# A change to a kernel

A Trainium2 kernel in raw Bass. Each change is traced through the code before it is run; then its result is given, and at the end why.

## The inputs

From the reference program:

~~~python
D_MODEL = 1024
BATCH = 1
SEQ = 256
DEPTH = 2
HEAD_DIM = 64
LRU_WIDTH = D_MODEL // 2
LRU_BLOCKS = LRU_WIDTH // HEAD_DIM
SB_HEADS = D_MODEL // 256
FOX_HEADS = D_MODEL // 256
SB_WIDTH = SB_HEADS * HEAD_DIM
FOX_WIDTH = FOX_HEADS * HEAD_DIM
D_MIX = LRU_WIDTH + SB_WIDTH + FOX_WIDTH
CONV_WIDTH = 4
LRU_C = 8.0
D_FF = 2816
Q_BLOCK = 128
N_SUB = 3
EPS = 1e-6
SPLIT_SIZES = (LRU_WIDTH, LRU_WIDTH,
               SB_WIDTH, SB_WIDTH, SB_WIDTH,
               FOX_WIDTH, FOX_WIDTH, FOX_WIDTH,
               FOX_HEADS)
N_IN = sum(SPLIT_SIZES)
SPLIT_POINTS = tuple(int(v) for v in np.cumsum(SPLIT_SIZES)[:-1])
CHUNK = 64
NEG_INF = -1e30
N_MIXERS = 4
GROUP_W = D_MODEL // N_MIXERS
D_MIX_2 = N_MIXERS * GROUP_W
POOL_WINDOWS = (2, 4, 8, 16)
N_POOL_GROUPS = len(POOL_WINDOWS)
POOL_GROUP = GROUP_W // N_POOL_GROUPS
CA_HEADS = GROUP_W // HEAD_DIM
CA_LEFT_CHUNKS = 8
CA_MAX_REL = 256
CA_REL_SIZE = CHUNK + CA_MAX_REL
SA_HEADS = GROUP_W // HEAD_DIM
def setup_inputs(seed=0):
    out = dict(first_inputs(seed))
    for name, value in second_inputs(seed + 1).items():
        if name != "x":
            out[name + "_2"] = value
    return out
def setup_inputs(seed=0):
    import zlib
    import numpy as np
    out = dict(_drawn_inputs(seed))
    spreads = {}
    factors = {'b_rgate': 8.0,
     'b_igate': 8.0,
     'g_mix_2': 3.311,
     'pool_scale_2': 4.66,
     'ca_rel_2': 2.877,
     'mla_g_cq_2': 8.0,
     'mla_g_ckv_2': 7.61,
     'g_group_2': 4.321,
     'g_ffn_2': 4.576}
    for name, (base, spread) in spreads.items():
        noise = np.random.default_rng([zlib.crc32(name.encode()), seed]).standard_normal(out[name].shape)
        drawn = base * np.exp(spread * noise) if base else spread * noise
        out[name] = jnp.asarray(drawn.astype(out[name].dtype))
    for name, factor in factors.items():
        out[name] = (out[name] * factor).astype(out[name].dtype)
    return out
~~~

## The kernel

This version passes the check below. Parts that the changes do not touch are left out, as marked.

~~~python
from contextlib import ExitStack
import numpy as np
import concourse.bass as bass
from concourse import mybir
F32 = mybir.dt.float32
F32R = mybir.dt.float32r
ALU = mybir.AluOpType
ACT = mybir.ActivationFunctionType
AX = mybir.AxisListType
D = 1024
S = 256
# ... lines 12 to 18 stand in the diff
NSLOT = 4
NSPLIT = 4
# ... lines 21 to 23 left out
def columns(spec):
    at, out = 0, {}
    for name, n in spec:
# ... lines 27 to 37 stand in the diff
                 (f"bi{_l}", 4), (f"gmix{_l}", 8), (f"gqk{_l}", 2), (f"bf{_l}", 1),
                 (f"bmod{_l}", 48), (f"g2mix{_l}", 8), (f"gcq{_l}", 2), (f"gckv{_l}", 1),
                 (f"ggroup{_l}", 8), (f"gffn{_l}", 8), (f"wf{_l}", 32)]
VEC, NVEC = columns(VEC_SPEC)
SUBS = [("ffn", 0, 0), ("mix1", 0, 1), ("ffn", 0, 2), ("ffn", 1, 0), ("mix1", 1, 1), ("ffn", 1, 2),
        ("mix2", 0, 0), ("ffn", 0, 1), ("mix2", 1, 0), ("ffn", 1, 1)]
# ... lines 44 to 50 stand in the diff
TR0 = {1: 0, 4: 3, 6: 6, 8: 15}
MIX_AT = {1: 0, 4: 1, 6: 2, 8: 3}
PROJ0 = {1: 0, 4: 10, 6: 20, 8: 30}
ROUNDS = {"mix1": ((0, 1, 2, 3), (6, 7, 4, 5)), "mix2": ((6, 7, 0, 1, 4, 5), (2, 3))}
OTILES = {"mix1": ((6, 0), (6, 1), (4, 0), (4, 1)), "mix2": ((6, 0), (0, 0), (6, 1), (0, 1), (4, 0), (4, 1), (2, 0), (2, 1))}
OUT0 = {1: 0, 4: 4, 6: 8, 8: 16}
ADA_AT = {"mix1": (3, 5, 8), "mix2": (1, 2, 3)}
def ada_halves(n, t):
# ... lines 59 to 65 stand in the diff
def build(nc, A):
    ctx = ExitStack()
    with ctx:
        def sb(name, shape, dtype=F32):
            return ctx.enter_context(nc.sbuf_tensor(name, shape, dtype))
        def sem(name):
            return ctx.enter_context(nc.semaphore(name))
        PS = ctx.enter_context(nc.psum_tensor("PS", [128, 8, 512], F32))
        ring = sb("ring", [128, NSLOT, SLOT])
        X = sb("X", [128, KD, S])
        HH = sb("HH", [128, KD, S + 2], F32R)
        HL = sb("HL", [128, KD, S + 2], F32R)
        WH = sb("WH", [128, NSPLIT, HALF], F32R)
        WL = sb("WL", [128, NSPLIT, HALF], F32R)
# ... lines 80 to 86 stand in the diff
        SM_ = sb("SMALL", [128, 188])
        R = sb("R", [128, S])
        CB = sb("CB", [128, 2, D])
# ... lines 90 to 97 stand in the diff
        s_t5, s_toe_sa, s_toe_ca, s_out = sem("s_t5"), sem("s_toe_sa"), sem("s_toe_ca"), sem("s_out")
        s_hi, s_lo, s_half = sem("s_hi"), sem("s_lo"), sem("s_half")
        s_cload, s_cb, s_mod, s_shift = sem("s_cload"), sem("s_cb"), sem("s_mod"), sem("s_shift")
        s_astep, s_dstep = sem("s_astep"), sem("s_dstep")
        s_xr, s_xg, s_xgl, s_fss, s_frs, s_fa, s_fd = (sem("s_" + k) for k in ("xr", "xg", "xgl", "fss", "frs", "fa", "fd"))
        s_xt, s_x0, s_sq, s_ss, s_r = sem("s_xt"), sem("s_x0"), sem("s_sq"), sem("s_ss"), sem("s_r")
        s_xn, s_hh, s_hl = sem("s_xn"), sem("s_hh"), sem("s_hl")
        s_ab, s_yh, s_yl, s_psum, s_free, s_early = (sem("s_" + k) for k in ("ab", "yh", "yl", "psum", "free", "early"))
# ... lines 106 to 112 stand in the diff
        s_atr, s_apt, s_apv = sem("s_atr"), sem("s_apt"), sem("s_apv")
        s_gnsq, s_gnss, s_gnr = sem("s_gnsq"), sem("s_gnss"), sem("s_gnr")
        s_gny, s_gnh, s_gnl = sem("s_gny"), sem("s_gnh"), sem("s_gnl")
        s_u, s_gate, s_gelusq, s_gelup, s_sig, s_lrut, s_lrue = (sem("s_" + k) for k in (
            "u", "gate", "gelusq", "gelup", "sig", "lrut", "lrue"))
        s_om, s_mult, s_ylru = sem("s_om"), sem("s_mult"), sem("s_ylru")
        s_wf, s_fabs, s_fln, s_F = sem("s_wf"), sem("s_fabs"), sem("s_fln"), sem("s_F")
        s_fxsq, s_fxss, s_fxr, s_fox = sem("s_fxsq"), sem("s_fxss"), sem("s_fxr"), sem("s_fox")
        s_z, s_zl, s_zs, s_cum, s_ze, s_spv, s_fsel = (sem("s_" + k) for k in ("z", "zl", "zs", "cum", "ze", "spv", "fsel"))
        s_tk, s_relu, s_wsum, s_sel = sem("s_tk"), sem("s_relu"), sem("s_wsum"), sem("s_sel")
        s_savt, s_sav, s_krp, s_gcq, s_msq, s_mss, s_mr, s_rq, s_mn, s_rope, s_qkr = (sem("s_" + k) for k in (
            "savt", "sav", "krp", "gcq", "msq", "mss", "mr", "rq", "mn", "rope", "qkr"))
        s_mq, s_mk, s_mv, s_mkv, s_mlamask, s_zcak = (sem("s_" + k) for k in ("mq", "mk", "mv", "mkv", "mlamask", "zcak"))
        s_t5mm, s_t5c, s_pmix, s_poolmm = (sem("s_" + k) for k in ("t5mm", "t5c", "pmix", "poolmm"))
        s_o, s_oss, s_od, s_ot, s_oh, s_ol = (sem("s_" + k) for k in ("o", "oss", "od", "ot", "oh", "ol"))
        s_op2, s_xp = sem("s_op2"), sem("s_xp")
        def const(name, n=None, rows=128):
            n = n or dict(CONST_SPEC)[name]
            return CN[0:rows, CONST[name]:CONST[name] + n]
        def vec(name, i=0, n=1):
            return VC[:, VEC[name] + i:VEC[name] + i + n]
        ident, ones, bd, ntri, partner, rev, causal, nones = (const(n) for n in (
            "ident", "ones", "bd", "ntri", "partner", "rev", "causal", "nones"))
        eps = const("eps")
        one = const("one")
        chunk_of = (const("chunk")[:, 128:256], const("chunk")[:, 0:256])
        def v3(ap, a):
            return ap.rearrange("p (a s) -> p a s", a=a)
        def pair(b):
# ... lines 142 to 173 left out
        class Scratch:
            at = 0
# ... lines 176 to 194 left out
        Scratch.at = max(Scratch.at, 2 * NF * S + 1536)
# ... lines 196 to 204 left out
        Scratch.at = SCR_N - 512
        JK = scr(256)
        DG = [scr(128) for _ in range(2)]
        Scratch.at = 0
# ... lines 209 to 218 left out
        IW = v3(scr(16), 2)
        iq_at = Scratch.at
# ... lines 221 to 227 stand in the diff
        ROT = scr(512)
        U2 = v3(ROT, 2)
        MV = v3(scr(512), 2)
        SKI = scr(256)
        Scratch.at = max(Scratch.at, 2 * NF * S + 1536)
# ... lines 233 to 242 left out
        XG = v3(SCR[:, 13000:15048], KD)
# ... lines 244 to 249 left out
        def softmax_of(t):
            return v3(P_SM[t], 4)
        def softmax2_of(a, t):
            n = 128 * (t + 1)
            return P2_SM[a % 2][:, 0:4 * n].rearrange("p (h k) -> p h k", h=4)
# ... lines 255 to 261 left out
        def ends_in(n, u):
            kt = depth_of(n)
# ... lines 264 to 281 left out
        def out_bank2(n, r, c):
            banks = out_banks(n, r)
# ... lines 284 to 291 left out
            return f"gmix{SUBS[n][1]}" if SUBS[n][0] == "mix1" else f"ggroup{SUBS[n][1]}"
        block = ctx.enter_context(nc.Block())
# ... lines 294 to 300 stand in the diff
                e.dma_start(CB[:, v, :], row).then_inc(s_cload, 16)
            spread_c(0)
            for p, (kind, i) in enumerate(loads):
# ... lines 304 to 309 left out
                if kind == "ada":
                    name, j = ada_source(i)
                    e.dma_start(ring[:, p % NSLOT, :], A[name][j]).then_inc(s_slot[p % NSLOT], 16)
# ... lines 313 to 315 left out
                if p == 2:
                    e.dma_start(x_rows, A["x"].rearrange("(t p) d -> p t d", p=128)).then_inc(s_xload, 16)
# ... lines 318 to 324 stand in the diff
                    e.dma_start(A["out"][128 * t:128 * t + 128, 512 * g:512 * g + 512],
# ... lines 326 to 328 left out
        def _(e):
            def toeplitz(dst, table, landed_sem):
                for c in range(4):
                    a, kt = 64 * (c % 2), c // 2
                    q0 = 64 * c - 128 * kt
                    src = bass.AP(tensor=table.tensor, offset=table.offset, ap=[[1, 64], [320, 4], [1, 256 - 64 * c]])
                    e.dma_start(dst[kt][a:a + 64, :, q0:], src).then_inc(landed_sem, 16)
# ... lines 336 to 338 left out
            for rows in (FQ[64:68, :, :], FK[96:100, :, :]):
                e.dma_start(rows.rearrange("p a s -> p (a s)"), A["onehead"]).then_inc(s_fsel, 16)
            def square_sums(m):
                for c in range(1, KD - 1):
# ... lines 343 to 345 left out
                    e.tensor_tensor(SQ[:, c, :], SQ[:, c - 1, :], SQ[:, c, :], ALU.add).then_inc(s_psum, 1)
            def softplus():
                z, x, s_, q_, p_ = SM_[:, 128:136], SM_[:, 136:144], SM_[:, 164:172], SM_[:, 172:180], SM_[:, 180:188]
                count = 0
                def step(ins):
                    nonlocal count
                    count += 1
                    ins.then_inc(s_pstep, 1)
                    e.wait_ge(s_pstep, count)
                def ts(out, a, c1, c2, op0, op1=None):
                    return e.tensor_scalar(out, a, c1, c2, op0) if op1 is None else e.tensor_scalar(out, a, c1, c2, op0, op1)
# ... lines 357 to 371 left out
                for l in range(2):
                    e.wait_ge(s_wfa, l + 1)
                    e.tensor_tensor(WFL[:, l, :], vec(f"wf{l}", 0, 32), WFH[:, l, :].bitcast(F32), ALU.subtract).then_inc(s_wfh, 1)
            softplus()
            for n, (kind, l, _) in enumerate(SUBS):
                if n > 0:
                    e.wait_ge(s_xn, 8 * n + 1)
                if kind == "mix1":
                    e.dma_start(SW1[:, :], A[f"gates{l}"]).then_inc(s_gates, 16)
                if kind == "mix2":
                    e.dma_start(SW2[:, 0:1536], A[f"mla{l}"]).then_inc(s_mlaw, 16)
                    e.dma_start(SW2[:, 1536:1792], A[f"poolw{l}"]).then_inc(s_poolw, 16)
                    row = A[f"pscale{l}"]
                    e.dma_start(PSR, bass.AP(tensor=row.tensor, offset=row.offset, ap=[[0, 128], [1, 256]])).then_inc(s_poolw, 16)
# ... lines 386 to 390 left out
                if n == 5:
                    for buf in (QH, KH, SAK, IK, PU, *TSA):
                        e.memset(buf, 0.0).then_inc(s_zero2, 1)
                    for buf in TCA:
                        e.memset(buf, -BIG).then_inc(s_zero2, 1)
                    e.wait_ge(s_zero2, 9)
                    for i, buf in enumerate((QH, KH)):
                        e.dma_start(buf[96:99, :, :].rearrange("p a s -> p (a s)"), A["mlamask"][i]).then_inc(s_mlamask, 16)
# ... lines 399 to 405 left out
        def _(e):
            def mm(out, lhsT, rhs, start=True, stop=True, skip=False):
                return e.matmul(out, lhsT, rhs, start=start, stop=stop, skip_group_check=skip)
            def cols(i, n, out, first):
                wh, wl = (v3(w, KD) for w in half_of(i))
# ... lines 411 to 432 left out
            def early(n, p, b):
                i = 2 * UNIT0[n] + p
                wh, wl = (v3(w, KD) for w in half_of(i))
# ... lines 436 to 470 left out
            def tokens(n, u, b, freed, between):
                e.wait_ge(s_proj, PROJ0[n] + freed)
                for i in range(2):
                    h = 2 * UNIT0[n] + 2 * u + i
                    wh, wl = (v3(w, 4) for w in half_of(h))
# ... lines 476 to 489 left out
            def turned_out(n, o):
                e.wait_ge(s_od, o + 1)
# ... lines 492 to 496 left out
            def out_round(n, r, between):
                ks, hr = ROUNDS[SUBS[n][0]][r], down_half(n) + r * len(ROUNDS[SUBS[n][0]][0])
                m8 = 8 * MIX_AT[n]
                for c in range(KD):
# ... lines 501 to 507 left out
                    for j, k in enumerate(ks):
                        i = len(ks) * c + j
                        h = hr + i // 8
                        wh, wl = (v3(w, KD) for w in half_of(h))
# ... lines 512 to 526 left out
                    for step in between.get(c, ()):
                        step()
            def turned_back(c):
                e.wait_ge(*((s_xg, c + 1) if c < KD - 1 else (s_xgl, 1)))
                for t in range(2):
                    last = e.transpose(PS[:, (6 if c < 4 else 0) + t, 128 * (c % 4):128 * (c % 4) + 128], XG[:, c, 128 * t:128 * t + 128], ident)
                if c % 4 == 3:
                    last.then_inc(s_xt, 1)
            def token_sums(c):
                e.wait_ge(s_sq, 8 * NSUB - 8 + c + 1)
                for t in range(2):
# ... lines 538 to 544 stand in the diff
                for i in range(KD * kt):
                    c, k, g = i // kt, i % kt, i % 8
                    h = h0 + i // 8
                    wh, wl = (v3(w, KD) for w in half_of(h))
                    if g == 0:
                        e.wait_ge(s_hi, h + 1)
                    if k == 0 and c >= len(banks):
                        e.wait_ge(s_x, 8 * n + c - len(banks) + 1)
# ... lines 553 to 563 stand in the diff
                        last.then_inc(s_op, 1)
                    if n == NSUB - 1 and k == kt - 1:
                        if c >= 2:
                            turned_back(c - 2)
                        if c == 6:
                            for b in range(5):
                                token_sums(b)
                if n == NSUB - 1:
                    turned_back(6)
                    token_sums(5)
                    token_sums(6)
                    token_sums(7)
                    turned_back(7)
            def ffn(n):
                j = FFN_AT[n]
                for f in range(NF):
                    if f >= 5:
                        e.wait_ge(s_glu, NF * j + f - 4)
                    for part in range(2):
                        if n > 0 and f < 2:
                            early(n, 2 * f + part, 2 + 2 * f + part)
# ... lines 585 to 591 stand in the diff
                def gate(i):
                    if i == 0:
# ... lines 594 to 609 left out
                def head_sums():
                    e.wait_ge(s_fxsq, l + 1)
                    e.wait_ge(s_fabs, l + 1)
                    for k in range(4):
                        last = mm(PS[:, 6 + k // 2, 256 * (k % 2):256 * (k % 2) + 256], bd, v3(FSQ, 4)[:, k, :])
                    last.then_inc(s_fxss, 1)
                def fox_score(t):
# ... lines 617 to 624 stand in the diff
                    last.then_inc(s_asc, 1)
                def fox_turn(t):
                    e.wait_ge(s_aex, a0 + t + 1)
                    for kt in range(t + 1):
                        r = t + kt
                        if r == 1:
                            e.wait_ge(s_gnr, l + 1)
                        if r == 2:
                            e.wait_ge(s_apt, r0 + 1)
                        for h in range(4):
                            last = e.transpose(PS[:, 6 + r % 2, 128 * h:128 * h + 128], softmax_of(t)[:, h, 128 * kt:128 * kt + 128], ident)
                        last.then_inc(s_atr, 1)
                def fox_values():
                    e.wait_ge(s_apt, r0 + 3)
                    e.wait_ge(s_proj, p0 + 9)
                    for t in range(2):
                        for h in range(4):
                            for kt in range(t + 1):
                                last = mm(PS[:, 6 + t, 64 * h:64 * h + 64], PT[:, t + kt, 128 * h:128 * h + 128],
                                          FXV[:, kt, 64 * h:64 * h + 64], start=kt == 0, stop=kt == t)
                        last.then_inc(s_apv, 1)
                def stick_scores(p):
                    e.wait_ge(s_aex, a0 + p + 1)
                    for h in (2 * p, 2 * p + 1):
                        z = PS[:, 2 + h, 0:384]
                        mm(z[:, 0:256], SBK[:, h, 0:128], SBQ[:, p, :], start=True, stop=False, skip=True)
                        last = mm(z[:, 256:384], SBK[:, h, 128:256], SBQ[:, p, 128:256], start=False, stop=False, skip=True)
                    last.then_inc(s_z, 1)
                def stick_sums(p):
                    e.wait_ge(s_zs, 2 * l + p + 1)
                    for h in (2 * p, 2 * p + 1):
# ... lines 656 to 663 stand in the diff
                    e.wait_ge(s_ze, 2 * l + 2)
                    e.wait_ge(s_proj, p0 + 10)
                    for h in range(4):
                        for kt in range(t + 1):
                            q = 128 * (t + kt)
# ... lines 669 to 714 left out
            def bias_of_distance():
                mm(PS[0:4, 7, 0:320], VC[0:32, VEC["t5"]:VEC["t5"] + 4], const("onehot", None, 32)).then_inc(s_t5mm, 1)
            def mixer2(n):
# ... lines 718 to 720 left out
                def latent(u, b, freed):
                    e.wait_ge(s_proj, p0 + freed)
                    out = PS[:, b, 0:256]
                    for i in range(2):
                        h = h0 + 2 * u + i
                        wh, wl = (v3(w, 4) for w in half_of(h))
# ... lines 727 to 734 left out
                def index_scores(t, g):
                    m = 128 * (t + 1)
                    per = 512 // m
# ... lines 738 to 740 left out
                    for j in range(per):
                        h = g * per + j
                        last = mm(PS[:, 4 + u % 2, m * j:m * j + m], IQ[:, h // 2, 128 * t:128 * t + 128], IK[:, h % 2, 0:m])
                    last.then_inc(s_tk, 1)
                def index_rows():
                    for t in range(2):
                        last = e.transpose(PS[:, 7, 128 * t:128 * t + 128], SKI[:, 128 * t:128 * t + 128], ident)
                    last.then_inc(s_savt, 1)
                def key_partner():
                    mm(PS[0:96, 3, 0:256], partner, SKI).then_inc(s_krp, 1)
                wn, wr, wp = v3(SW2[:, 0:512], 2), v3(SW2[:, 512:768], 2), v3(SW2[:, 768:1024], 2)
                wk, wv, pw = SW2[:, 1024:1280], SW2[:, 1280:1536], SW2[:, 1536:1792]
# ... lines 753 to 765 left out
                def latent_sums():
# ... lines 767 to 770 left out
                    mm(PS[:, 6, 0:256], ones, MSQ[:, 2, :]).then_inc(s_mss, 1)
# ... lines 772 to 784 left out
                def mla_score(a, t):
                    scores_free(a)
                    s3 = score_bank(n, 2, t)
# ... lines 788 to 795 left out
                def sa_score(a, t):
                    m = 128 * (t + 1)
                    scores_free(a)
                    e.wait_ge(s_sel, 2 * l + t + 1)
# ... lines 800 to 806 stand in the diff
                        last = toe(s3, t, h, TSA)
                    last.then_inc(s_asc, 1)
                def ca_score(a, t):
                    scores_free(a)
                    s3 = score_bank(n, 2, t)
# ... lines 812 to 815 left out
                def turn(a, t, r):
                    e.wait_ge(s_aex, a + 1)
                    for kt in range(t + 1):
                        if r + kt >= r0 + 2:
                            e.wait_ge(s_apt, r + kt - 1)
                        for h in range(4):
                            last = e.transpose(PS[:, 4 + (r + kt) % 2, 128 * h:128 * h + 128],
                                               softmax2_of(a, t)[:, h, 128 * kt:128 * kt + 128], ident)
                        last.then_inc(s_atr, 1)
                def attend(a, t, r, o, of):
                    e.wait_ge(s_apt, r)
                    if o > o0:
                        e.wait_ge(s_o, o)
                    for h in range(4):
                        for kt in range(t + 1):
                            last = mm(PS[:, 6, 64 * h:64 * h + 64], PT2[:, kt, 128 * h:128 * h + 128], of(kt, h),
# ... lines 832 to 911 left out
            e.wait_ge(s_const, 16)
            e.wait_ge(s_xload, 16)
            for rows, b in ((x_rows, 0), (xr_rows, 4)):
                if b == 4:
                    e.wait_ge(s_xr, 2)
                for c in range(KD):
                    for t in range(2):
                        q = 256 * (c % 2) + 128 * t
                        last = e.transpose(PS[:, b + c // 2, q:q + 128], rows[:, t, 128 * c:128 * c + 128], ident)
                    if c % 2:
                        last.then_inc(s_xt, 1)
# ... lines 923 to 928 stand in the diff
                    mixer2(n)
                else:
                    ffn(n)
# ... lines 932 to 935 left out
        def _(e):
            count = {"step": 0, "half": 0}
            def step(ins):
                count["step"] += 1
                ins.then_inc(s_astep, 1)
                e.wait_ge(s_astep, count["step"])
            def lnexp():
                e.preload_act_table_set(LNEXP)
            def hi_half(i):
# ... lines 945 to 951 left out
                e.activation(half_of(i)[0], slot_of(("unit", u))[:, w * (i % 2):w * (i % 2) + w], ACT.Copy).then_inc(s_hi, 1)
# ... lines 953 to 955 left out
            def gained(m, c):
# ... lines 957 to 961 left out
                e.activation(HH[:, c, 0:S], X[:, c, :], ACT.Copy, scale=AB[:, 8 * m + c:8 * m + c + 1]).then_inc(s_yh, 1)
            def square(m, c):
                e.activation(SQ[:, c, :], X[:, c, :], ACT.Square).then_inc(s_sq, 1)
# ... lines 965 to 978 left out
            def renewed(n, c):
# ... lines 980 to 985 left out
                if n + 1 == NSUB and c < KD - 1:
                    e.activation(XG[:, c, :], X[:, c, :], ACT.Copy, scale=vec("gfinal", c)).then_inc(s_xg, 1)
# ... lines 988 to 993 left out
            def ffn(n):
                j = FFN_AT[n]
                def rounded(f):
                    e.wait_ge(s_glu, NF * j + f + 1)
                    e.activation(AH[:, f, :], G6[:, 3 + f % 3, :], ACT.Copy).then_inc(s_ah, 1)
# ... lines 999 to 1007 left out
                for f in range(2 if n > 0 else 0, NF):
# ... lines 1009 to 1014 left out
                    if f == NF - 1:
                        hi_half(2 * (UNIT0[n] + NF + 1))
# ... lines 1017 to 1022 stand in the diff
                    e.activation(G6[:, f % 3, :], PS[:, up_bank(f), 0:256], ACT.Silu).then_inc(s_silu, 1)
                hi_half(2 * (UNIT0[n] + NF + 1) + 1)
                rounded(NF - 1)
# ... lines 1026 to 1042 left out
            def tile_out(n, o):
                at, t = OTILES[SUBS[n][0]][o - OUT0[n]]
# ... lines 1045 to 1049 left out
            def mixer1(n):
# ... lines 1051 to 1053 left out
                def projected(u, out, b, scale=1.0):
                    e.wait_ge(s_half, h0 + 2 * u + 2)
                    e.activation(out, pair(b), ACT.Copy, scale=scale).then_inc(s_proj, 1)
# ... lines 1057 to 1063 left out
                def stick_logs(p):
# ... lines 1065 to 1068 left out
                    e.activation(l_, l_, ACT.Ln, bias=one, scale=1.0).then_inc(s_zl, 1)
# ... lines 1070 to 1072 left out
                def exponents(t):
                    p3, s3, st = softmax_of(t), score_bank(n, (2, 4)[t], t), stat[t]
# ... lines 1075 to 1079 left out
                def by_keys(r):
                    e.wait_ge(s_atr, r0 + r + 1)
                    e.activation(PT[:, r, :], PS[:, 6 + r % 2, :], ACT.Copy).then_inc(s_apt, 1)
# ... lines 1083 to 1169 left out
            def mixer2(n):
# ... lines 1171 to 1182 left out
                def positive(t, g):
                    m = 128 * (t + 1)
                    per = 512 // m
# ... lines 1186 to 1189 left out
                def exponents2(a, t, scale, turns):
                    p3, s3, st = softmax2_of(a, t), score_bank(n, 2, t), stat[a % 2]
                    at = 4 if a < a0 + 2 else 0
# ... lines 1193 to 1347 left out
        def _(e):
            count = {"step": 0}
            def step(ins):
                count["step"] += 1
                ins.then_inc(s_dstep, 1)
                e.wait_ge(s_dstep, count["step"])
            def ts(out, a, s1, s2, op0, op1):
                return e.tensor_scalar(out, a, s1, s2, op0) if s2 is None else e.tensor_scalar(out, a, s1, s2, op0, op1)
            def tt(out, a, b, op):
                return e.tensor_tensor(out, a, b, op)
            def stt(out, a, s, b, op0, op1):
                return e.scalar_tensor_tensor(out=out, in0=a, scalar=s, in1=b, op0=op0, op1=op1)
            def lo_half(i):
# ... lines 1361 to 1364 left out
                wh, wl = half_of(i)
                e.wait_ge(s_hi, i + 1)
                tt(wl, slot_of(("unit", u))[:, w * (i % 2):w * (i % 2) + w], wh.bitcast(F32), ALU.subtract).then_inc(s_lo, 1)
# ... lines 1368 to 1386 left out
            def gains(m):
                g = vec(f"gnorm{m // 3}", 8 * (m % 3), 8) if m < 6 else vec((f"g2mix{(m - 6) // 2}", f"gffn{(m - 6) // 2}")[m % 2], 0, 8)
                e.wait_ge(s_mod, 12 * m + 8 if m > 0 else 4)
                stt(AB[:, 8 * m:8 * m + 8], MOD[:, 24 * m + 8:24 * m + 16], 1.0, g, ALU.add, ALU.mult).then_inc(s_ab, 1)
            def norm(m):
                e.wait_ge(s_r, m)
                for c in range(KD):
                    gain = AB[:, 8 * m + c:8 * m + c + 1]
                    stt(SQ[:, c, :], X[:, c, :], gain, R[:, :], ALU.mult, ALU.mult).then_inc(s_xn, 1)
# ... lines 1396 to 1407 left out
            def early(n, u, out):
# ... lines 1409 to 1412 left out
                tt(out, b[:, :, 0:S], R.rearrange("p (o s) -> p o s", o=1).to_broadcast([128, 2, S]), ALU.mult).then_inc(s_early, 1)
            def gates(n):
                gcol = MOD[:, 24 * n + 16:24 * n + 24]
                e.wait_ge(s_mod, 12 * n + 12)
                if n < 6 and SUBS[n][0] == "ffn":
                    step(ts(gcol, gcol, 1.0, 0.5, ALU.add, ALU.mult))
                elif n < 6:
                    step(ts(gcol, gcol, 1.0, None, ALU.add, None))
                if n + 1 < NSUB:
# ... lines 1422 to 1429 stand in the diff
                gates(n)
                first = NTICK[kind] - depth_of(n) // 2
                for t in range(first, NTICK[kind]):
                    if t > NF:
                        lo(UNIT0[n] + t + 1)
                    for c in ends_in(n, t - first):
                        residual(n, c)
                        if n == NSUB - 1 and c == KD - 1:
                            e.wait_ge(s_x, 8 * NSUB)
                            ts(XG[:, c, :], X[:, c, :], vec("gfinal", c), None, ALU.mult, None).then_inc(s_xgl, 1)
# ... lines 1440 to 1442 left out
            def ffn(n):
                j = FFN_AT[n]
                def product(f):
                    e.wait_ge(s_silu, NF * j + f + 1)
# ... lines 1447 to 1451 left out
                def remainder(f):
                    e.wait_ge(s_ah, NF * j + f + 1)
                    tt(AL[:, f, :], G6[:, 3 + f % 3, :], AH[:, f, :].bitcast(F32), ALU.subtract).then_inc(s_al, 1)
# ... lines 1455 to 1473 left out
                lo_half(2 * (UNIT0[n] + NF + 1))
                remainder(NF - 1)
                lo_half(2 * (UNIT0[n] + NF + 1) + 1)
                down(n)
            def diagonal(n, o):
                e.wait_ge(s_oss, o + 1)
                if o >= OUT0[n] + 2:
                    e.wait_ge(s_ot, o - 1)
                ts(DG[o % 2], ident, SM_[:, 114 + o % 2:115 + o % 2], None, ALU.mult, None).then_inc(s_od, 1)
            def tile_rest(n, o):
                at, t = OTILES[SUBS[n][0]][o - OUT0[n]]
                q = slice(128 * t, 128 * t + 128)
                e.wait_ge(s_oh, o + 1)
                for c in range(2):
                    last = stt(YL[:, at + c, q], PS[:, turn_bank(n, o), 256 + 128 * c:384 + 128 * c], vec(gains_of(n), at + c),
                               YH[:, at + c, q].bitcast(F32), ALU.mult, ALU.subtract)
                last.then_inc(s_ol, 1)
            def partial(n, c):
                e.wait_ge(*summed2(n, 0, c))
                stt(X[:, c, :], out_bank2(n, 0, c), MOD[:, 24 * n + 16 + c:24 * n + 17 + c], X[:, c, :], ALU.mult,
                    ALU.add).then_inc(s_xp, 1)
            def mixer1(n):
# ... lines 1496 to 1500 left out
                def conv(i):
# ... lines 1502 to 1507 left out
                    stt(U[:, i, :], LX[:, i, 0:256], VC[:, cw + i:cw + i + 1], U[:, i, :], ALU.mult, ALU.add).then_inc(s_u, 1)
# ... lines 1509 to 1516 left out
                def maxima(t):
                    e.wait_ge(s_asc, a0 + t + 1)
                    e.tensor_reduce(stat[t][:, 0:4], score_bank(n, (2, 4)[t], t), AX.X, ALU.max, negate=True).then_inc(s_amx, 1)
                def fox_tile(t):
# ... lines 1521 to 1524 left out
                    tt(v3(OT[t], 4), v3(PS[:, 6 + t, 0:256], 4),
                       st[:, 12:16].rearrange("p (h o) -> p h o", o=1).to_broadcast([128, 4, 64]), ALU.mult).then_inc(s_o, 1)
# ... lines 1527 to 1590 left out
                for k in range(4):
                    stt(LG[:, k, :], LG[:, k, :], vec(f"gmix{l}", k), GT[:, 0, :], ALU.mult, ALU.mult).then_inc(s_gny, 1)
# ... lines 1593 to 1624 left out
                for c in range(KD):
                    e.wait_ge(*summed2(n, 1, c))
                    stt(X[:, c, :], out_bank2(n, 1, c), MOD[:, 24 * n + 16 + c:24 * n + 17 + c], X[:, c, :], ALU.mult,
                        ALU.add).then_inc(s_x, 1)
# ... lines 1629 to 1633 left out
            def mixer2(n):
# ... lines 1635 to 1649 left out
                def largest(t, rounds):
                    m = 128 * (t + 1)
                    m8 = stat[2 + t][:, 0:8]
                    for r in rounds:
# ... lines 1654 to 1657 left out
                        step(e.match_replace(WK[t][:, 0:m], m8, src, LOWEST))
                def selected(t):
# ... lines 1660 to 1666 stand in the diff
                    e.wait_ge(s_proj, p0 + 3)
                    tt(k1, SKI[96:128, :], cos[96:128, :], ALU.mult)
                    e.wait_ge(s_krp, l + 1)
                    step(tt(k2, PS[64:96, 3, 0:256], sin[64:96, :], ALU.mult))
                    tt(KH[64:96, :, :], k1.rearrange("p (o s) -> p o s", o=1).to_broadcast([32, 4, 256]),
                       k2.rearrange("p (o s) -> p o s", o=1).to_broadcast([32, 4, 256]), ALU.add).then_inc(s_qkr, 1)
                def query_turn():
                    cos, sin = const("cos"), const("sin")
# ... lines 1675 to 1682 left out
                def latent_norm():
                    e.wait_ge(s_mr, l + 1)
                    stt(CKV, CKV, vec(f"gckv{l}"), MSQ[:, 3, :], ALU.mult, ALU.mult).then_inc(s_mn, 1)
# ... lines 1686 to 1697 left out
                def attended2(a, o):
# ... lines 1699 to 1703 left out
                    tt(v3(OT[o % 4], 4), v3(PS[:, 6, 0:256], 4),
                       st[:, 12:16].rearrange("p (h o) -> p h o", o=1).to_broadcast([128, 4, 64]), ALU.mult).then_inc(s_o, 1)
# ... lines 1706 to 1727 left out
                ts(SM_[:, 120:122], vec(f"gcq{l}", 0, 2), float(96 ** -0.5), None, ALU.mult, None).then_inc(s_gcq, 1)
# ... lines 1729 to 1853 left out
def constants():
# ... lines 1855 to 1870 left out
    cos, sin = np.cos(ang), np.sin(ang)
# ... lines 1872 to 1890 left out
    onehot = np.zeros((32, 320))
    onehot[bucket, np.arange(320)] = 1.0
    put("onehot", onehot)
    return c
def lay_out(a):
# ... lines 1896 to 1912 left out
    for l in range(2):
# ... lines 1914 to 1953 left out
        part, at = {}, 0
# ... lines 1955 to 1989 left out
def program(nc, arrays):
    A = {}
    for name, x in arrays.items():
        A[name] = nc.dram_tensor("in_" + name, x.shape, F32, kind="ExternalInput").ap()
    A["t5rel"] = nc.dram_tensor("t5rel", (4, 320), F32, kind="Internal").ap()
    A["out"] = nc.dram_tensor("out", (256, 1024), F32, kind="ExternalOutput").ap()
# ... lines 1996 to 2004 left out
~~~

## The check

Each version is built for the chip and then run in the instruction-level simulator with its race detector on. The run must end, and the outputs must be finite and agree with the reference within bounds. A version can fail by a data race, a semaphore race, a deadlock, NaN or inf, wrong values, a read of memory that it has not written, or a refusal by the build. The simulator fills memory that was never written with NaN and refuses most reads of bytes that still belong to an earlier tile. The race detector takes semaphore waits and drains, with what follows from them, as order. Queue order serves between TensorE's matmuls and transposes, except in the row-tile case below; on another engine it does not order a compute instruction's write after an earlier compute instruction's read, whatever the distance. It also counts as data races, when nothing orders them, two engines on one PSUM bank and 32-partition quadrant, reads included; two matmuls from different row tiles of one tiling mode into one bank and quadrant; and two Pool instructions in which different Q7 cores both read or both write the same 16 partitions, the cores being counted from each operand's start partition. A wait on an engine's compute instruction covers its earlier compute instructions. Most reads of SBUF or PSUM bytes last written under another tensor's name are refused, padding included.

## Change 1, to the kernel above

~~~diff
--- before.py
+++ after.py
@@ -12,7 +12,7 @@
 KD = 8
 NF = 22
 EPS = 1e-6
-BIG = 1.0e30
+BIG = 2.0 ** 100
 LOWEST = -3.0e38
 SLOT = 2048
 HALF = 1024
@@ -27,11 +27,11 @@
         out[name] = at
         at += n
     return out, at
-CONST_SPEC = [("ident", 128), ("ones", 128), ("eps", 1), ("one", 1), ("bd", 128), ("ntri", 128), ("partner", 96), ("rev", 128), ("cos", 256), ("sin", 256),
+CONST_SPEC = [("bd", 128), ("ntri", 128), ("partner", 96), ("rev", 128), ("cos", 256), ("sin", 256),
               ("cnt", 512), ("causal", 128), ("nones", 128), ("chunk", 256), ("sbpos", 128), ("sb01", 128),
-              ("onehot", 320)]
+              ("onehot", 320), ("ident", 128), ("ones", 128), ("eps", 1), ("one", 1)]
 CONST, NCONST = columns(CONST_SPEC)
-FIRST = CONST["bd"]
+FIRST = CONST["ident"]
 VEC_SPEC = [("gfinal", 8), ("t5", 4), ("lam", 8)]
 for _l in range(2):
     VEC_SPEC += [(f"bada{_l}", 72), (f"gnorm{_l}", 24), (f"convw{_l}", 16), (f"convb{_l}", 4), (f"br{_l}", 4),
@@ -44,7 +44,7 @@
 NSUB = len(SUBS)
 NTICK = {"ffn": 33, "mix1": 14, "mix2": 14}
 FIRST_ADA = 8
-ADA_N = (21, 3, 20, 20, 3, 20, 3, 20, 2, 0)
+ADA_N = (22, 2, 20, 21, 0, 22, 0, 21, 0, 4)
 NADA = 120
 FFN_AT = {n: j for j, n in enumerate(n for n in range(NSUB) if SUBS[n][0] == "ffn")}
 ATT0 = {1: 0, 4: 2, 6: 4, 8: 10}
@@ -59,7 +59,8 @@
     first = FIRST_ADA + sum(ADA_N[:n])
     halves = range(2 * ADA_N[n])
     if SUBS[n][0] == "ffn":
-        at = [q for q in halves if 3 + q * (NTICK["ffn"] - 3) // len(halves) == t]
+        ticks = NF - 3 if n == NSUB - 1 else NTICK["ffn"] - 3
+        at = [q for q in halves if 3 + q * ticks // len(halves) == t]
     else:
         at = [q for q in halves if ADA_AT[SUBS[n][0]][q // 2] == t]
     return [(first + q // 2, q % 2) for q in at]
@@ -80,7 +81,10 @@
         WFH = sb("WFH", [128, 2, 32], F32R)
         WFL = sb("WFL", [128, 2, 32], F32R)
         SQ = sb("SQ", [128, KD, S])
+        cn_at = nc.sbuf_base
         CN = sb("CN", [128, NCONST])
+        identr, causalr, sbposr = (nc.alloc_sbuf_tensor_at(k + "r", [128, 128], F32R, offset=cn_at + 4 * CONST[k])
+                                   for k in ("ident", "causal", "sbpos"))
         VC = sb("VC", [128, NVEC])
         MOD = sb("MOD", [128, 240])
         AB = sb("AB", [128, 96])
@@ -90,8 +94,8 @@
         SCR_N = 22248
         scr_at = nc.sbuf_base
         SCR = sb("SCR", [128, SCR_N])
-        AH = nc.alloc_sbuf_tensor_at("AH", [128, NF, S], F32R, offset=scr_at)
-        AL = nc.alloc_sbuf_tensor_at("AL", [128, NF, S], F32R, offset=scr_at + 4 * NF * S)
+        AHL = nc.alloc_sbuf_tensor_at("AHL", [128, NF, 2, S], F32R, offset=scr_at)
+        AH, AL = AHL[:, :, 0, :], AHL[:, :, 1, :]
         s_slot = [sem(f"s_slot{i}") for i in range(NSLOT)]
         s_const, s_const_rest, s_vec, s_xload = sem("s_const"), sem("s_const_rest"), sem("s_vec"), sem("s_xload")
         s_gates, s_mlaw, s_poolw = sem("s_gates"), sem("s_mlaw"), sem("s_poolw")
@@ -106,7 +110,7 @@
         s_pstep, s_lamr = sem("s_pstep"), sem("s_lamr")
         s_silu, s_glu, s_ah, s_al = sem("s_silu"), sem("s_glu"), sem("s_ah"), sem("s_al")
         s_op, s_x = sem("s_op"), sem("s_x")
-        s_lam, s_lame, s_wfa = sem("s_lam"), sem("s_lame"), sem("s_wfa")
+        s_lam, s_lame, s_wfa, s_exact = sem("s_lam"), sem("s_lame"), sem("s_wfa"), sem("s_exact")
         s_prep, s_wfh, s_zero1, s_zero2 = sem("s_prep"), sem("s_wfh"), sem("s_zero1"), sem("s_zero2")
         s_proj = sem("s_proj")
         s_asc, s_amx, s_aex = sem("s_asc"), sem("s_amx"), sem("s_aex")
@@ -221,7 +225,9 @@
         IQ = v3(scr(1088)[:, 0:1024], 4)
         PW, P2 = v3(SCR[:, iq_at:iq_at + 544], 2), v3(SCR[:, iq_at + 544:iq_at + 1088], 2)
         SC = [scr(128), scr(256)]
+        wk_at = scr_at + 4 * Scratch.at
         WK = [scr(128), scr(256)]
+        WKR = [nc.alloc_sbuf_tensor_at(f"WKR{t}", [128, 128 * (t + 1)], F32R, offset=wk_at + 512 * t) for t in range(2)]
         CQ = v3(scr(512), 2)
         CAQ = CQ
         CKV = scr(256)
@@ -294,7 +300,7 @@
         @block.sync
         def _(e):
             e.dma_start(VC[:, :], A["vecs"]).then_inc(s_vec, 16)
-            e.dma_start(CN[:, 0:FIRST], A["consts"][:, 0:FIRST]).then_inc(s_const, 16)
+            e.dma_start(CN[:, FIRST:], A["consts"][:, FIRST:]).then_inc(s_const, 16)
             crow = A["crow"]
             def spread_c(v):
                 row = bass.AP(tensor=crow.tensor, offset=crow.offset + D * v, ap=[[0, 128], [1, D]])
@@ -318,7 +324,7 @@
                 if p == 13:
                     spread_c(1)
                 if p == 14:
-                    e.dma_start(CN[:, FIRST:], A["consts"][:, FIRST:]).then_inc(s_const_rest, 16)
+                    e.dma_start(CN[:, 0:FIRST], A["consts"][:, 0:FIRST]).then_inc(s_const_rest, 16)
             for g in range(2):
                 for t, done in enumerate((s_fa, s_fd)):
                     e.wait_ge(done, g + 1)
@@ -538,7 +544,7 @@
                     last = mm(PS[:, 2, t:t + 1], SQ[:, c, 128 * t:128 * t + 128], one, start=c == 0 and t == 0, stop=c == KD - 1, skip=True)
                 if c == KD - 1:
                     last.then_inc(s_fss, 1)
-            def out_proj(n, xh, xl, ready):
+            def out_proj(n, ready):
                 kt = depth_of(n)
                 h0 = down_half(n)
                 banks = (4, 5, 0, 1, 2, 3)
@@ -553,11 +559,15 @@
                     if c == 0:
                         ready(k)
                     out = PS[:, banks[c % len(banks)], 0:256]
-                    mm(out, wh[:, g, :], xh(k), start=k == 0, stop=False)
-                    mm(out, wh[:, g, :], xl(k), start=False, stop=False)
+                    if c < KD - 1:
+                        both = PS[:, banks[c % len(banks)], :]
+                        mm(both, wh[:, g, :], AHL[:, k, :, :].rearrange("p a s -> p (a s)"), start=k == 0, stop=k == kt - 1, skip=True)
+                    else:
+                        mm(out, wh[:, g, :], AH[:, k, :], start=k == 0, stop=False)
+                        mm(out, wh[:, g, :], AL[:, k, :], start=False, stop=False)
                     if g == 0:
                         e.wait_ge(s_lo, h + 1)
-                    last = mm(out, wl[:, g, :], xh(k), start=False, stop=k == kt - 1)
+                    last = mm(out, wl[:, g, :], AH[:, k, :], start=False, stop=k == kt - 1, skip=c < KD - 1)
                     if g == 7:
                         last.then_inc(s_half, 1)
                     elif k == kt - 1:
@@ -585,7 +595,7 @@
                         else:
                             cols(2 * (UNIT0[n] + f) + part, n, PS[:, up_bank(f), 256 * part:256 * part + 256],
                                  f == (2 if n > 0 else 0) and part == 0)
-                out_proj(n, lambda k: AH[:, k, :], lambda k: AL[:, k, :], lambda k: e.wait_ge(s_al, NF * j + k + 1))
+                out_proj(n, lambda k: e.wait_ge(s_al, NF * j + k + 1))
             def mixer1(n):
                 l = SUBS[n][1]
                 a0, r0, p0, o0 = ATT0[n], TR0[n], PROJ0[n], OUT0[n]
@@ -617,8 +627,8 @@
                     s3 = score_bank(n, (2, 4)[t], t)
                     per = 4 // (t + 1)
                     for h in range(0, 4, per):
-                        mm(s3[:, h:h + per, 128 * t:128 * t + 128], ident,
-                           causal.rearrange("p (o k) -> p o k", o=1).to_broadcast([128, per, 128]), start=True, stop=False, skip=True)
+                        mm(s3[:, h:h + per, 128 * t:128 * t + 128], identr[:, :],
+                           causalr[:, :].rearrange("p (o k) -> p o k", o=1).to_broadcast([128, per, 128]), start=True, stop=False, skip=True)
                     for h in range(4):
                         last = mm(s3[:, h, :], FQ[0:100, h, 128 * t:128 * t + 128], FK[0:100, h, 0:128 * (t + 1)],
                                   start=False, stop=True, skip=True)
@@ -656,8 +666,8 @@
                         c, s_ = PS[:, 2 + h, 0:384], SBS[p][:, h % 2, :]
                         mm(c, ntri, s_, start=False, stop=False, skip=True)
                         mm(c[:, 128:256], nones, s_[:, 256:384], start=False, stop=False, skip=True)
-                        last = mm(v3(c, 3)[:, 0:3:2, :], ident,
-                                  const("sbpos").rearrange("p (o k) -> p o k", o=1).to_broadcast([128, 2, 128]),
+                        last = mm(v3(c, 3)[:, 0:3:2, :], identr[:, :],
+                                  sbposr[:, :].rearrange("p (o k) -> p o k", o=1).to_broadcast([128, 2, 128]),
                                   start=False, stop=True, skip=True)
                     last.then_inc(s_cum, 1)
                 def stick_values(t):
@@ -800,7 +810,7 @@
                     s3 = score_bank(n, 2, t)
                     for h in range(0, 4, 512 // m):
                         per = 512 // m
-                        mm(s3[:, h:h + per, :], ident, WK[t][:, 0:m].rearrange("p (o k) -> p o k", o=1).to_broadcast([128, per, m]),
+                        mm(s3[:, h:h + per, :], identr[:, :], WKR[t][:, :].rearrange("p (o k) -> p o k", o=1).to_broadcast([128, per, m]),
                            start=True, stop=False, skip=True)
                     for h in range(4):
                         mm(s3[:, h, :], SAQ[:, h // 2, 128 * t:128 * t + 128], SAK[:, h % 2, 0:m], start=False, stop=False, skip=True)
@@ -923,6 +933,7 @@
             for n, (kind, l, _) in enumerate(SUBS):
                 if n == 1:
                     e.wait_ge(s_const_rest, 16)
+                    e.wait_ge(s_exact, 3)
                 if kind == "mix1":
                     mixer1(n)
                 elif kind == "mix2":
@@ -1017,6 +1028,9 @@
                     if n == 0 and f == 16:
                         e.wait_ge(s_cload, 32)
                         e.activation(CB[:, 1, :], CB[:, 1, :], ACT.Silu).then_inc(s_cb, 1)
+                        e.wait_ge(s_const_rest, 16)
+                        for exact, k in ((identr, "ident"), (causalr, "causal"), (sbposr, "sbpos")):
+                            e.activation(exact[:, :], const(k), ACT.Copy).then_inc(s_exact, 1)
                     if f >= 3:
                         e.wait_ge(s_al, NF * j + f - 2)
                     e.wait_ge(s_half, 2 * (UNIT0[n] + f) + 2)
@@ -1422,8 +1436,10 @@
                     gains(n + 1)
             def residual(n, c):
                 e.wait_ge(*summed(n, c))
-                banks = (4, 5, 0, 1, 2, 3)
-                stt(X[:, c, :], PS[:, banks[c % 6], 0:256], MOD[:, 24 * n + 16 + c:24 * n + 17 + c], X[:, c, :], ALU.mult,
+                b = (4, 5, 0, 1, 2, 3)[c % 6]
+                if c < KD - 1:
+                    step(stt(X[:, c, :], PS[:, b, 256:512], MOD[:, 24 * n + 16 + c:24 * n + 17 + c], X[:, c, :], ALU.mult, ALU.add))
+                stt(X[:, c, :], PS[:, b, 0:256], MOD[:, 24 * n + 16 + c:24 * n + 17 + c], X[:, c, :], ALU.mult,
                     ALU.add).then_inc(s_x, 1)
             def down(n):
                 kind = SUBS[n][0]
@@ -1660,7 +1676,7 @@
                     m = 128 * (t + 1)
                     wk = WK[t][:, 0:m]
                     step(tt(wk, wk, SC[t][:, 0:m], ALU.not_equal))
-                    ts(wk, wk, BIG, -BIG, ALU.mult, ALU.add).then_inc(s_sel, 1)
+                    ts(WKR[t][:, :], wk, BIG, -BIG, ALU.mult, ALU.add).then_inc(s_sel, 1)
                 def key_turn():
                     cos, sin = const("cos"), const("sin")
                     k1, k2 = ROT[64:96, 0:256], ROT[64:96, 256:512]
~~~

### Trace

1. Hunks in order.
- BIG becomes 2^100: masks, TCA memset, `selected`.
- CONST_SPEC moves ident, ones, eps, one to the end; FIRST = CONST["ident"].
- ADA_N is redistributed; `ada_halves` uses NF-3 ticks for n = 9.
- New F32R tensors identr, causalr, sbposr are allocated over CN's columns.
- AH and AL become views of one tensor AHL [128, 22, 2, 256].
- New semaphore s_exact.
- WKR[t], F32R, is allocated over WK[t] in SCR.
- The two CN DMAs swap ranges (s_const, s_const_rest).
- `out_proj` uses a 512-column matmul into the whole bank for c < 7.
- fox_score, stick_sums and sa_score read identr, causalr, sbposr, WKR.
- TensorE waits s_exact >= 3 at n == 1.
- ScalarE copies three constants in place at n = 0, f = 16.
- `residual` adds columns 256:512 for c < 7.
- `selected` writes WKR[t].

2. Constant layout. Columns before ident: 128+128+96+128+256+256+512+128+128+256+128+128+320 = 2592, so FIRST = 2592 and NCONST = 2850. The early DMA `CN[:, FIRST:]` carries ident, ones, eps and one under s_const, as before. The late DMA carries the rest under s_const_rest. Offsets from cn_at: causal 4·1504 = 6016, sbpos 4·2016 = 8064, ident 4·2592 = 10368 bytes, all element-aligned. `constants()` places by name (`put("onehot", onehot)`), so the host layout follows the new order.

3. ADA counts. Old sum: 21+3+20+20+3+20+3+20+2+0 = 112. New sum: 22+2+20+21+0+22+0+21+0+4 = 112, and 8+112 = 120 = NADA. `gates(n)` waits s_mod >= 12n+12 and `gains(n+1)` waits 12n+20. If s_mod counts ada units, the cumulative totals after each sub are 30, 32, 52, 73, 73, 95, 95, 116, 116, 120. The needs for gains are 20, 32, 44, 56, 68, 80, 92, 104, 116, and gates(9) needs 120. Each is met, with equality at n = 1, 8 and 9. For n = 9 there are 8 halves at ticks 3 + q·19//8 = 3, 5, 7, 10, 12, 14, 17, 19, all before the down phase at tick 22 where `gates(9)` stands. For n = 1, q//2 is 0 or 1, inside ADA_AT. For n = 0, 44 halves fall at 3 + q·30//44, from 3 to 32, below NTICK 33. The lines that increment s_mod are left out.

4. `out_proj`, c < 7, kt = 22. At k = 0, `both` (512 fp32, one bank) has start=True and overwrites both halves. The `wl` matmul adds onto 0:256. At k = 21 both carry stop with skip set. Columns 0:256 hold wh·AH + wl·AH and columns 256:512 hold wh·AL. `AHL[:, k, :, :]` is 512 contiguous elements, within the moving limit. For c = 7 the old three-matmul form stays, with bank banks[1] = 5. Bank reuse at c = 6 and 7 waits `s_x >= 8n + c - 6 + 1`. That increment sits on the second `stt` of `residual`, which follows the stepped first one, so both reads precede the overwrite.

5. Does the upper half collide? Banks 2 and 3 are now written whole at c = 4 and 5. At n = 9, `token_sums` writes PS[:, 2, 0:2] at c = 6 after waiting s_sq for chunk 0 only at first. `turned_back(4)`, issued just before, waits s_xg >= 5, which may show that residual(9, 4) has finished with bank 2 by then. XG[4] is computed from X[4] in `renewed`, whose waits are left out. The upper half belongs to the same bank, so it needs the same order as the lower half. In `residual`, `step` orders the write of X[c] before the second `stt` reads it. The sum gate·upper + gate·lower + X is the old value.

6. AHL spans 22·2·256·4 = 45056 bytes, the same range that AH and AL covered. ScalarE writes AH[f] and VectorE writes AL[f] after s_ah; the bytes are disjoint. `ready(k)` waits s_al, which follows s_ah, so both are written under the name AHL before the matmul reads them.

7. The in-place copy. `e.activation(exact[:, :], const(k), ACT.Copy)` reads CN and writes the same bytes under the names identr, causalr and sbposr. Is causal or sbpos landed? `e.wait_ge(s_const_rest, 16)` closes that. The DMA is issued at p = 14 on the sync queue; the ring waits before it are left out. Is the write of ident ordered after TensorE's opening transposes that read ident? ScalarE at f = 16 has passed s_half waits on matmuls of f = 15, which are later TensorE instructions, and a wait covers the earlier ones. This closes the write-after-read question. TensorE's reads of identr, causalr and sbposr follow `e.wait_ge(s_exact, 3)`. All three increments come from one engine, once.

8. Who reads the old names afterwards? After the copy, bytes 10368 to 10880 of CN were last written under identr. The name `ident` is still `const("ident")`, a view of CN. These printed lines keep it: `e.transpose(PS[:, 6 + r % 2, ...], softmax_of(t)[...], ident)` in `fox_turn`, the transposes in `turn`, `index_rows` and `turned_back`, and `ts(DG[o % 2], ident, ...)` in `diagonal` on VectorE. No printed line rewrites those columns under CN after n = 0: the only CN writers are the two DMAs, and the s_const one lands before the opening transposes. In mixer1(1), `fox_turn(0)` reads `ident` after TensorE passed s_exact >= 3, so the read comes after the identr write on every schedule. The check refuses most reads of bytes last written under another tensor's name. The read is ordered, so it is not a race. VectorE's `diagonal(1, 0)` waits s_oss, whose producer is left out, and reads the same bytes. Whichever of these runs first, it is a read under CN of bytes owned by identr. `causal` and `sbpos` have no remaining printed reader under CN.

9. WKR. WK[0] is 128 columns = 512 bytes, so WKR[1] at wk_at + 512 matches WK[1], provided `scr` does not pad; its body is left out. `selected` reads wk under SCR, writes WKR[t], and `sa_score` waits s_sel and reads WKR. In layer 1, `match_replace(WK[t], ...)` writes under SCR; the source of its first round is left out. The values are 0 or -2^100, a power of two. identr and WKR are both F32R SBUF operands of TensorE, written by compute engines with F32R outputs. This first matters at n = 6, after step 8.

10. Build. The new tensors alias existing space, so SBUF does not grow; one semaphore is added. Whether the builder accepts an F32R broadcast moving operand, or an activation whose input and output alias under two names, the Trainium skill does not say.

11. Weighing. Steps 2 to 7 show no race or deadlock in the printed lines, with some s_mod and ring waits unseen. Step 8 gives a fault on every schedule: in the first mixer, `ident` is read through CN after its bytes were rewritten as identr. It precedes anything in mixer2. A build refusal would come earlier but rests on no printed line. The forecast is a refused read of bytes that belong to another tensor.

Verdict before the run: it reads memory that it has not written, or goes out of bounds (chance of passing: 30 in 100).

### Result

The version read memory that it had not written, or went out of bounds.

~~~text
RuntimeError: Attempt to read data for sbuf tensor CN (id: 15) accessed memory that's potentially conflicting with
  - identr_49 (line 86, 
~~~

## Trying a fix

Step 8 found this fault: CN (id: 15) is the tensor being read, and identr_49, allocated at line 86, owns the bytes; the message is cut after that. Post-copy readers need the name identr, the opening transposes CN. A separate copy would need 1536 bytes where roughly 328 remain.

~~~diff
--- before.py
+++ after.py
@@ -138,4 +138,5 @@
         ident, ones, bd, ntri, partner, rev, causal, nones = (const(n) for n in (
             "ident", "ones", "bd", "ntri", "partner", "rev", "causal", "nones"))
+        ident, causal = (k[:, :].bitcast(F32) for k in (identr, causalr))
         eps = const("eps")
         one = const("one")
@@ -928,5 +929,5 @@
                     for t in range(2):
                         q = 256 * (c % 2) + 128 * t
-                        last = e.transpose(PS[:, b + c // 2, q:q + 128], rows[:, t, 128 * c:128 * c + 128], ident)
+                        last = e.transpose(PS[:, b + c // 2, q:q + 128], rows[:, t, 128 * c:128 * c + 128], const("ident"))
                     if c % 2:
                         last.then_inc(s_xt, 1)
~~~

The opening transposes keep the DMA's name, and every later use of `ident`, left-out lines included, reads identr's bytes as F32 after `s_exact`. `causal` is renamed alike against a left-out reader. No space or semaphore is added. Risks are a left-out `const("sbpos")` reader, a left-out early use of `ident`, and a second naming fault around WKR or AHL that the first one hid. These seem less likely than a pass. Chance of passing: 77 in 100.

The patched version passed the check.

The run confirms that the naming fault is gone and that no second one showed; the patched version was not run on a chip. Waits and data flow are unchanged, so it only quiets the check, and gives up nothing. The `causal` rename guards against a guessed left-out reader, and was not tested alone. "1536 bytes" counts all three tensors; the identity alone needs 512, still more than the 328.

## Why change 1 failed

The rule is the check's own: most reads of bytes last written under another tensor's name are refused. Before the change the DMA under CN was the identity's last writer, so every read through CN agreed with it. After the change the last writer is ScalarE's in-place copy under identr, while the later uses of `ident` still read through CN. By the code, the renamed view addresses the same bytes behind the same waits, so only the checker objects; a chip would read the same data in both versions (not run).

The trace in hindsight. Step 8 decided it and named the five printed readers that need the new name. Step 3 guessed that s_mod counts ada units and compared end-of-sub totals with waits that, in the `ffn` subs, stand at the start of the down phase. Step 5 rested on the left-out waits of `renewed`, step 7 on left-out ring waits, and step 9 on the left-out `scr` and `match_replace` source. The message, raised in the simulator, settles step 10: the builder accepted the aliased copy and the F32R broadcast operands. The pass of the patched version bears out the conclusions of steps 3, 5, 7 and 9 for the simulator only. The last sentence of step 5 is too strong: the sum is the old value only up to fp32 rounding, since the two halves are now accumulated apart and added to X one after the other. The message does not say which reader came first.

To carry over. When a change allocates a second tensor over existing SBUF bytes and writes through the new name, list every later reader of the old name. Under this check most of them must read through the name that last wrote the bytes, by a bitcast where the dtype differs.
